# A change to a kernel

A Trainium2 kernel in Tile. Each change is traced through the code before it is run; then its result is given, and at the end why.

## The inputs

From the reference program:

~~~python
D_MODEL = 1024
BATCH = 1
SEQ = 512
DEPTH = 2
GRID_W = 64
CTX_LEN = 256
D_MIX = D_MODEL
CONV_W = D_MIX // 4
CONV_GROUPS = 4
CONV_K = 31
GLA_W = D_MIX // 4
GLA_HEADS = 4
GLA_DV = GLA_W // GLA_HEADS
GLA_DK = GLA_DV // 2
GLA_RANK = 16
GLA_GATE_NORM = 16.0
GLA_CHUNK = 64
ATT_W = D_MIX - CONV_W - GLA_W
HEAD_DIM = 64
N_HEADS = ATT_W // HEAD_DIM
N_KV_HEADS = 2
Q_BLOCK = 128
ROPE_BASE = 10000.0
ROT_FREQS = HEAD_DIM // 4
D_FF = 2816
N_MOD = 9
EPS = 1e-6
IN_SIZES = (CONV_W, CONV_W, GLA_HEADS * GLA_DK, GLA_HEADS * GLA_DK, GLA_W, GLA_W,
            GLA_RANK, GLA_RANK, ATT_W, N_KV_HEADS * HEAD_DIM, N_KV_HEADS * HEAD_DIM)
IN_WIDTH = sum(IN_SIZES)
kernel_name = "hymba_style_conv_gla_gqa_macaron_dit"
_drawn_inputs = setup_inputs
def setup_inputs(seed: int = 0) -> dict:
    key = jax.random.key(seed)
    ks = jax.random.split(key, 20)
    nrm = lambda k, shape, s: jax.random.normal(k, shape, jnp.float32) * s
    D = D_MODEL
    return {
        "x": nrm(ks[0], (BATCH, SEQ, D), 1.0),
        "c": nrm(ks[1], (BATCH, D), 1.0),
        "ctx": nrm(ks[2], (BATCH, CTX_LEN, D), 1.0),
        "c_ctx": nrm(ks[3], (D,), 1.0),
        "w_ada": nrm(ks[4], (DEPTH, D, N_MOD * D), 0.5 * D ** -0.5),
        "b_ada": nrm(ks[5], (DEPTH, N_MOD * D), 0.02),
        "g_norm": 1.0 + nrm(ks[6], (DEPTH, 3, D), 0.02),
        "w_ffn_in": nrm(ks[7], (DEPTH, 2, D, 2 * D_FF), D ** -0.5),
        "w_ffn_out": nrm(ks[8], (DEPTH, 2, D_FF, D), D_FF ** -0.5),
        "w_in": nrm(ks[9], (DEPTH, D, IN_WIDTH), D ** -0.5),
        "w_out": nrm(ks[10], (DEPTH, D_MIX, D), D_MIX ** -0.5),
        "w_dw": nrm(ks[11], (DEPTH, CONV_K, CONV_W), CONV_K ** -0.5),
        "b_dw": nrm(ks[12], (DEPTH, CONV_W), 0.02),
        "conv_norm_g": 1.0 + nrm(ks[13], (DEPTH, CONV_W), 0.02),
        "conv_norm_b": nrm(ks[14], (DEPTH, CONV_W), 0.02),
        "w_gla_gate": nrm(ks[15], (DEPTH, 2, GLA_RANK, GLA_HEADS * GLA_DK), GLA_RANK ** -0.5),
        "b_gla_gate": nrm(ks[16], (DEPTH, 2, GLA_HEADS * GLA_DK), 0.1),
        "gla_norm_g": 1.0 + nrm(ks[17], (DEPTH, GLA_HEADS, GLA_DV), 0.02),
        "q_norm_g": 1.0 + nrm(ks[18], (DEPTH, HEAD_DIM), 0.02),
        "k_norm_g": 1.0 + nrm(ks[19], (DEPTH, HEAD_DIM), 0.02),
    }
def setup_inputs(seed=0):
    import zlib
    import numpy as np
    out = dict(_drawn_inputs(seed))
    spreads = {}
    factors = {'ctx': 2.811,
     'g_norm': 6.318,
     'b_dw': 43.465,
     'conv_norm_g': 64.0,
     'conv_norm_b': 64.0,
     'b_gla_gate': 8.0,
     'gla_norm_g': 8.0,
     'q_norm_g': 8.0,
     'k_norm_g': 8.0}
    for name, (base, spread) in spreads.items():
        noise = np.random.default_rng([zlib.crc32(name.encode()), seed]).standard_normal(out[name].shape)
        drawn = base * np.exp(spread * noise) if base else spread * noise
        out[name] = __import__('jax').numpy.asarray(drawn.astype(out[name].dtype))
    for name, factor in factors.items():
        out[name] = (out[name] * factor).astype(out[name].dtype)
    return out
~~~

## The kernel

This version passes the check below. Parts that the changes do not touch are left out, as marked.

~~~python
import collections
import itertools
from contextlib import ExitStack
import concourse.bass as bass
import concourse.tile as tile
from concourse import mybir
from concourse._compat import with_exitstack
F32 = mybir.dt.float32
F32R = mybir.dt.float32r
I32 = mybir.dt.int32
AF = mybir.ActivationFunctionType
ALU = mybir.AluOpType
AX = mybir.AxisListType
PSUM = bass.MemoryType.PSUM
P = 128
D = 1024
KT = D // P
NX = 512
NCT = 256
T = NX + NCT
DEPTH = 2
FT = 22
N_MOD = 9
CONV_K = 31
EPS = 1e-6
TOKW = 416
O_BADA = 0
O_GN = 72
O_WDW = O_GN + 24
O_BDW = O_WDW + 62
O_CNG = O_BDW + 2
O_CNB = O_CNG + 2
O_GLG = O_CNB + 2
O_QN = O_GLG + 2
O_KN = O_QN + 1
CSTS = O_KN + 1
O_WG = CSTS
CSTW = O_WG + 256
G_ID = 0
G_CEN = 128
G_HM = 256
G_SEL = 260
G_UM = 262
G_ONE = 390
G_SEV = 391
GLBS = 394
G_UF = 394
G_UB = G_UF + 128
G_SF = G_UF + 256
G_SB = G_UF + 384
G_COS = G_UF + 512
G_SIN = G_COS + 512
GLBW = G_SIN + 512
SEGX = (0, NX)
SEGC = (NX, NCT)
SLOTS = {"a": 4, "b": 4, "c": 2, "d": 6, "A": 8, "E": 5, "F": 4, "v": 1, "q": 2, "m": 4}
HOLD = 2
ORDER = ['k001k1coos2oo2r', 'k101ock0o2323soro']
PD = [0, 1, 0, 1, 2, 2, 2, 2]
GN = [13, 16, 18, 19, 22, 24]
PC = [0, 1, 0, 1, 1, 1, 1, 0]
TAPS = 16
TP = 0
CP = 6
NS = [1, 4, 5]
APS = 0
FS = [2, 2]
FP = 1
FN = 2
FSTEP = 1
AM = 0
LA = 2
HEADS = 4
RAW = 4
RING = 5
DRAW = 2
DRING = 3
@with_exitstack
def backbone_kernel(ctx: ExitStack, tc: tile.TileContext, xT_d, cT_d, wada_d, w1_d, w2_d, wt_d, wk_d, wo_d,
                    cst_d, glb_d, out_d):
    nc = tc.nc
    const = ctx.enter_context(tc.tile_pool(name="const", bufs=1))
    wp = ctx.enter_context(tc.tile_pool(name="wp", bufs=1))
    sp = ctx.enter_context(tc.tile_pool(name="sp", bufs=1))
    sm = ctx.enter_context(tc.tile_pool(name="sm", bufs=4))
    big = ctx.enter_context(tc.tile_pool(name="big", bufs=2, space=PSUM))
    sml = ctx.enter_context(tc.tile_pool(name="sml", bufs=2, space=PSUM))
    park = ctx.enter_context(tc.tile_pool(name="park", bufs=1, space=bass.MemoryType.DRAM))
    glb = const.tile([P, GLBS], F32, name="glb")
    cst = [const.tile([P, CSTS], F32, name=f"cst{l}") for l in range(DEPTH)]
    mods = [const.tile([P, 2, N_MOD * KT], F32, name=f"mods{l}") for l in range(DEPTH)]
    gs = [const.tile([P, 2, 3 * KT], F32, name=f"gs{l}") for l in range(DEPTH)]
    spad = const.tile([P, 2 * KT + 30], F32, name="spad")
# ... lines 94 to 101 left out
    def slot(tag, name, shape=(P, T), dt=F32):
        return sp.tile(list(shape), dt, tag=tag, name=name, bufs=SLOTS[tag[0]])
    def htiles(g, name, n=T):
        hh = [slot(("aaaacddd"[k]) + g, f"{name}h{k}", (P, n), F32R) for k in range(KT)]
        hl = [slot(("bbbbcddd"[k]) + g, f"{name}l{k}", (P, n), F32R) for k in range(KT)]
        return hh, hl
    def bigt(name):
        return big.tile([P, 1024], F32, tag="big", name=name)
    def smlt(name, shape=(P, 512), tag="sml"):
        return sml.tile(list(shape), F32, tag=tag, name=name, bufs=2 if tag == "sml" else 1)
    def load(src, n=1024):
        r = wp.tile([P, 1024], F32, tag="raw", name="raw", bufs=RAW)
        nc.sync.dma_start(out=r[:, :n], in_=src)
        return r
    def load_half(src):
        r = wp.tile([P, 512], F32, tag="rawd", name="rawd", bufs=DRAW)
        nc.sync.dma_start(out=r[:, :src.shape[1]], in_=src)
        return r
    def unit(src, tag="w"):
        n = src.shape[1]
        w = wp.tile([P, 2, 512], F32R, tag=tag, name=tag, bufs=RING if tag == "w" else DRING)
        split(w[:, 0, :n], w[:, 1, :n], src)
        return w[:, 0], w[:, 1]
    def load_split(src, n=512):
        r = load(src, 2 * n)
        u = [unit(r[:, i * n:(i + 1) * n], ("w", "wd")[i]) for i in range(2)]
        return lambda k: tuple(v[:, k % 4 * P:(k % 4 + 1) * P] for v in u[k // 4])
    def split(hi, lo, src):
        nc.scalar.copy(out=hi, in_=src)
        nc.vector.tensor_tensor(out=lo, in0=src, in1=hi.bitcast(F32), op=ALU.subtract)
    def rsqrt(v, n):
        y = sm.tile([P, 12], F32, tag="rsq_y", name="rsq_y")[:, :n]
        nv = sm.tile([P, 12], F32, tag="rsq_n", name="rsq_n")[:, :n]
        a = sm.tile([P, 12], F32, tag="rsq_a", name="rsq_a")[:, :n]
# ... lines 136 to 145 left out
    def ada_out(l, m, ks, nv, src):
        n = len(ks)
        c = m * KT + ks[0]
        for v in range(nv):
            d = mods[l][:, v, c:c + n]
            nc.vector.tensor_tensor(out=d, in0=src(v), in1=cst[l][:, O_BADA + c:O_BADA + c + n], op=ALU.add)
            if m % 3 == 1:
                e = (m // 3) * KT + ks[0]
                nc.vector.scalar_tensor_tensor(out=gs[l][:, v, e:e + n], in0=d, scalar=1.0,
                                               in1=cst[l][:, O_GN + e:O_GN + e + n], op0=ALU.add, op1=ALU.mult)
            elif m in (2, 8):
                nc.vector.tensor_scalar(out=d, in0=d, scalar1=0.5, scalar2=None, op0=ALU.mult)
    def ada(l, todo):
        work = [(m, half, b) for m in todo for half in range(2) for b in range(2)]
        def fetch(m, half, b):
            rs = [slot("m", "adaw", (P, 512)) for _ in range(4)]
            for k, r in enumerate(rs):
                nc.sync.dma_start(out=r, in_=wada_d[l, m, 4 * b + k, :, half * 512:(half + 1) * 512])
            return rs
        nxt = fetch(*work[0])
        yield
        for i, (m, half, b) in enumerate(work):
            nv = 1 if l == DEPTH - 1 and m >= 5 else 2
            if b == 0:
                ps = smlt("adaps", tag="ao")
            for k, r in enumerate(nxt):
                nc.tensor.matmul(out=ps[32 * k:32 * k + 32, :], lhsT=spad[:, 2 * (4 * b + k):][:, :32], rhs=r, start=b == 0,
                                 stop=b == 1, skip_group_check=True, tile_position=(0, 32 * k))
            if i + 1 < len(work) and b == 0:
                nxt = fetch(*work[i + 1])
            if b == 1:
# ... lines 177 to 182 left out
                for s in range(4):
                    nc.tensor.matmul(out=ps[:, 2 * s:2 * s + 2], lhsT=a[:, s * P:(s + 1) * P], rhs=sev,
                                     start=True, stop=True, skip_group_check=True)
                ada_out(l, m, range(4 * half, 4 * half + 4), nv, lambda v: ps[:, v:8:2])
            yield
    def ada_first(l):
# ... lines 189 to 196 left out
        for m in (1, 0):
            ps = smlt("adaps", tag=("ao", "pj")[m])
            for k in range(KT):
                for half in range(2):
                    r = slot(next(tags), "adaw", (P, 512))
                    nc.sync.dma_start(out=r, in_=wada_d[l, m, k, :, half * 512:(half + 1) * 512])
                    for s in range(4):
                        c = 2 * (4 * half + s)
                        nc.tensor.matmul(out=ps[:, c:c + 2], lhsT=r[:, s * P:(s + 1) * P], rhs=sc[:, k, :],
                                         start=(k == 0 and c == 0), stop=(k == KT - 1), skip_group_check=True)
            ada_out(l, m, range(KT), 2, lambda v: ps[:, v:2 * KT:2])
            yield
    def chain(*gens):
        for g in gens:
            yield from g
    def advance(gen, n=1):
        for _ in range(n):
            if next(gen, StopIteration) is StopIteration:
                return
    xt = [None] * KT
    class Stats:
        def __init__(self):
            self.acc = {}
            self.last = {}
            self.n = collections.Counter()
        def square(self, seg, k):
            t0, n = seg
            self.n[t0] += 1
            if self.n[t0] == 1:
                self.acc[t0] = slot("m", "acc", (P, 512))
                nc.scalar.activation(out=self.acc[t0][:, :n], in_=xt[k][:, t0:t0 + n], func=AF.Square)
                return False
            s = slot("m", "sq", (P, 512))
            nc.scalar.activation(out=s[:, :n], in_=xt[k][:, t0:t0 + n], func=AF.Square)
            if self.n[t0] < KT:
                nc.vector.tensor_tensor(out=self.acc[t0][:, :n], in0=self.acc[t0][:, :n], in1=s[:, :n], op=ALU.add)
                return False
            self.last[t0] = s
            return True
        def spread(self, seg):
            t0, n = seg
            nt = n // P
            srcs = [self.acc[t0][:, :n], self.last[t0][:, :n]]
            st = bigt("st")
            self.rb = rb = st[:, 512:1024]
            for i, src in enumerate(srcs):
                for t in range(nt):
                    nc.tensor.matmul(out=st[:, t:t + 1], lhsT=src[:, t * P:(t + 1) * P], rhs=ones,
                                     start=(i == 0 and t == 0), stop=(i == len(srcs) - 1 and t == nt - 1), skip_group_check=True)
            var = sm.tile([P, 4], F32, tag="var", name="var")
            nc.vector.tensor_scalar(out=var[:, :nt], in0=st[:, :nt], scalar1=1.0 / D, scalar2=EPS,
                                    op0=ALU.mult, op1=ALU.add)
            r = rsqrt(var[:, :nt], nt)
            yield
            for t in range(nt):
                nc.tensor.transpose(out=rb[:, t * P:(t + 1) * P], in_=r[:, t:t + 1].to_broadcast([P, P]),
                                    identity=ident)
            yield
    class Norm(Stats):
        def __init__(self, l, j, g):
            super().__init__()
            self.l, self.j, self.g = l, j, g
            self.hh = None
            self.pending = iter(())
        def feed(self, seg, k, j):
            done = self.square(seg, k)
            if seg == SEGX:
                advance(self.pending, PD[j])
            if done:
                advance(self.pending, KT)
                self.pending = self.finish(seg)
                if seg == SEGX:
                    advance(self.pending, KT + 2)
        def finish(self, seg):
            l, j = self.l, self.j
            t0, n = seg
            v = 0 if t0 < NX else 1
            if self.hh is None:
                self.hh, self.hl = htiles(self.g, "n")
            yield from self.spread(seg)
            rb = self.rb
            for k in range(KT):
                a = slot("F", "nrm")
                hi, lo = self.hh[k][:, t0:t0 + n], self.hl[k][:, t0:t0 + n]
                shift = mods[l][:, v, 3 * j * KT + k:3 * j * KT + k + 1]
                nc.vector.scalar_tensor_tensor(out=a[:, :n], in0=xt[k][:, t0:t0 + n],
                                               scalar=gs[l][:, v, j * KT + k:j * KT + k + 1], in1=rb[:, :n],
                                               op0=ALU.mult, op1=ALU.mult)
                nc.scalar.activation(out=hi, in_=a[:, :n], func=AF.Identity, bias=shift)
                nc.vector.scalar_tensor_tensor(out=lo, in0=a[:, :n], scalar=shift, in1=hi.bitcast(F32), op0=ALU.add,
                                               op1=ALU.subtract)
                yield
    class Combos(Stats):
        TAGS = {"b": ["a2"] * 4 + ["b2"] * 4, "13": ["d2"] * 4 + ["c1"] * 2 + ["d1"] * 2, "24": ["a1"] * 4 + ["b1"] * 4,
                "22": ["d1"] * 4}
        def __init__(self, l, j, nh, room):
            super().__init__()
            self.l, self.j, self.nh, self.w = l, j, nh, nh + 2
            self.r = slot("v", "rinv", (P, 2, self.w))
            nc.gpsimd.memset(self.r[:, :, nh:], 1.0)
            self.pending = iter(())
            self.x = {n: [None] * 4 for n in ("11", "21", "22", "T1", "T2", "T3", "T4")}
            self.b, self.room = {}, ("F", room)
            self.have = collections.Counter()
        def half(self, h):
            return (h * self.nh, self.nh)
        def parts(self, h):
            a, b = h * self.nh, (h + 1) * self.nh
            return [(t, n, v) for t, n, v in ((a, min(b, NX) - a, 0), (max(a, NX), b - max(a, NX), 1)) if n > 0]
        def feed(self, h, k, j):
            done = self.square(self.half(h), k)
            advance(self.pending)
            l, nh = self.l, self.nh
            i, p = divmod(k, 4)
            if (h, p) not in self.b:
                self.b[h, p] = slot(self.room[h], f"h{h}", (P, 2, self.w))
            a = self.b[h, p]
            for t, n, v in self.parts(h):
                o = t - h * nh
                nc.scalar.activation(out=a[:, i, o:o + n], in_=xt[k][:, t:t + n], func=AF.Copy,
                                     scale=gs[l][:, v, self.j * KT + k:self.j * KT + k + 1])
            c = 3 * self.j * KT + k
            nc.scalar.copy(out=a[:, i, nh:], in_=mods[l][:, v, c:c + 1].to_broadcast([P, 2]))
            self.have[h, p] += 1
            if self.have[h, p] == 2:
                self.combine(h, p)
            if done:
                self.pending = chain(self.pending, self.factors(h))
        def factors(self, h):
            yield from self.spread(self.half(h))
            nc.scalar.copy(out=self.r[:, h, :self.nh], in_=self.rb[:, :self.nh])
            yield
        def pair(self, name, src, tags, p, names):
            hi = slot(tags[2 * p], name + "h", (P, 2, self.w), F32R)
            lo = slot(tags[2 * p + 1], name + "l", (P, 2, self.w), F32R)
            split(hi, lo, src)
            for e, n in enumerate(names):
                self.x[n][p] = hi[:, e], lo[:, e]
        def combine(self, h, p):
            a = self.b[h, p]
            if h == 0:
                self.pair("xb", a, self.TAGS["b"], p, ("11", "21"))
                return
            b = self.b[0, p]
            t = slot("E", "t13", (P, 2, self.w))
            nc.vector.tensor_tensor(out=t[:, 0], in0=a[:, 0], in1=b[:, 0], op=ALU.subtract)
            nc.gpsimd.tensor_tensor(out=b[:, 0], in0=a[:, 1], in1=t[:, 0], op=ALU.subtract)
            nc.vector.tensor_tensor(out=t[:, 1], in0=a[:, 1], in1=a[:, 0], op=ALU.subtract)
            nc.gpsimd.tensor_tensor(out=b[:, 1], in0=b[:, 1], in1=b[:, 0], op=ALU.subtract)
            self.pair("xt", t, self.TAGS["13"], p, ("T1", "T3"))
            c = slot(self.TAGS["22"][p], "x22", (P, 2, self.w), F32R)
            split(c[:, 0], c[:, 1], a[:, 1])
            self.x["22"][p] = c[:, 0], c[:, 1]
            self.pair("xt", b, self.TAGS["24"], p, ("T2", "T4"))
    def mm3(outs, w, m, segs, first, last):
        for o, (t0, n) in zip(outs, segs):
            nc.tensor.matmul(out=o, lhsT=w[0], rhs=m[0][:, t0:t0 + n], start=first, stop=False)
        for o, (t0, n) in zip(outs, segs):
            nc.tensor.matmul(out=o, lhsT=w[0], rhs=m[1][:, t0:t0 + n], start=False, stop=False)
        for o, (t0, n) in zip(outs, segs):
            nc.tensor.matmul(out=o, lhsT=w[1], rhs=m[0][:, t0:t0 + n], start=False, stop=last)
    def add_gated(l, mod, d, seg, o):
        t0, n = seg
        for a, b, v in ((t0, min(t0 + n, NX), 0), (max(t0, NX), t0 + n, 1)):
            if b > a:
                x = xt[d][:, a:b]
                nc.vector.scalar_tensor_tensor(out=x, in0=o[:, a - t0:b - t0],
                                               scalar=mods[l][:, v, mod * KT + d:mod * KT + d + 1],
                                               in1=x, op0=ALU.mult, op1=ALU.add)
    def plan():
        last = FT // 2 - 1
        seq = [("h1", f) for f in range(HEADS)] + [("h2", f) for f in range(HEADS)]
        downs = collections.deque(("d", c, d) for c in range(last - 1) for d in range(KT))
        late = []
        def add(f, r):
            seq.append(("p", f, r))
            seq.extend(late)
            late.clear()
        for c in range(last + 1):
            fs = (2 * c, 2 * c + 1)
            prods = [r for r in range(7) if 2 * c >= HEADS or r > 1]
            if c in (0, last):
                for r in prods:
                    for f in fs:
                        add(f, r)
                        if downs and r == 0:
                            seq.append(downs.popleft())
                late += [("g", f) for f in fs]
                continue
            for f in fs:
                for r in prods:
                    add(f, r)
                    if r in (3, 5, 0 if 2 * c >= HEADS else 6) or r == 2 and f > 2:
                        seq.append(downs.popleft())
                late.append(("g", f))
        return seq + late
    PLAN = plan()
    class Feed:
        def __init__(self, l, i):
            self.units = collections.deque()
            self.free = 0
            self.src = self.ups(l, i)
            self.dunits = collections.deque()
            self.dsrc = self.downs(l, i)
        def fill(self, n):
            for _ in range(n):
                u = next(self.src, None)
                if u is None:
                    self.free += 1
                else:
                    self.units.append(u)
        def dfill(self, n):
            for _ in range(n):
                u = next(self.dsrc, None)
                if u is not None:
                    self.dunits.append(u)
        def get(self, n):
            return [self.units.popleft() for _ in range(n)]
        def dget(self, n):
            return [self.dunits.popleft() for _ in range(n)]
        def downs(self, l, i):
            lo, hi = slice(0, 512), slice(512, 1024)
            groups = [(fs, c) for n in range(FT // 2 - 2) for fs in [(2 * n, 2 * n + 1)] for c in (lo, hi)]
            groups = [(f, c) for fs, c in groups for f in fs] + [(f, lo) for f in range(FT - 4, FT - 1)]
            load = lambda n: load_half(w2_d[l, i, groups[n][0], :, groups[n][1]])
            r = [load(n) for n in range(DRAW)]
            for n in range(len(groups)):
                u = unit(r.pop(0), "wd")
                if n + DRAW < len(groups):
                    r.append(load(n + DRAW))
                yield u
        def ups(self, l, i):
            lo, hi = slice(0, 512), slice(512, 1024)
            pool = lambda out, a, b, op=ALU.subtract: nc.gpsimd.tensor_tensor(out=out, in0=a, in1=b, op=op)
            raws, s1 = {}, {}
            loads = [("h", f) for f in range(HEADS)] + [("u", f) for f in range(FT)]
            made = itertools.count()
            def stage(n):
                while len(raws) <= n and len(raws) < len(loads):
                    kind, f = loads[len(raws)]
                    raws[kind, f] = [load(w1_d[l, i, f])] + ([load(w1_d[l, i, FT + f])] if kind == "u" else [])
            def sums(f):
                if f >= FT or f in s1:
                    return
                ra, ru = raws["u", f]
                s1[f] = slot("q", "s1", (P, 512))
                pool(s1[f], ru[:, lo], ru[:, hi], ALU.add)
                pool(ru[:, lo], ra[:, lo], ru[:, lo])
                if f < HEADS:
                    pool(ra[:, lo], s1[f], ra[:, lo])
                    pool(ra[:, hi], ra[:, hi], ra[:, lo])
            def one(f, r):
                ra, ru = raws["u", f]
                if r == 0:
                    u = unit(ra[:, lo])
                    pool(ra[:, lo], s1[f], ra[:, lo])
                elif r == 1:
                    u = unit(ra[:, hi])
                    pool(ra[:, hi], ra[:, hi], ra[:, lo])
                else:
                    u = unit({2: s1[f], 3: ra[:, lo], 4: ru[:, lo], 5: ra[:, hi], 6: ru[:, hi]}[r])
                return u
            stage(HEADS - 1)
            for item in PLAN:
                if item[0] == "h1":
                    yield unit(raws["h", item[1]][0][:, lo])
                elif item[0] == "h2":
                    yield unit(raws["h", item[1]][0][:, hi])
                    if item[1] == 1:
                        stage(HEADS)
                    elif item[1] == 3:
                        stage(HEADS + 1)
                        sums(0)
                        sums(1)
                elif item[0] == "p":
                    f, r = item[1:]
                    if f > 1 and r == (2 if f < HEADS else 0):
                        stage(HEADS + f + (f < FT - 1))
                    sums(f)
                    yield one(f, r)
                    if r == 4 and f % 2 == 1 and f + 2 == FT - 1:
                        stage(HEADS + f + 1)
                        sums(f + 1)
                    elif r == 4 and f > 1 and f + 1 < FT:
                        sums(f + 1)
            rs = []
            for n, (f, c) in enumerate([(FT - 1, lo)] + [(f, hi) for f in range(FT - 4, FT)]):
                rs.append(load(w2_d[l, i, f, :, c], 512))
                if n:
                    yield unit(rs.pop(0)[:, :512])
            yield unit(rs.pop(0)[:, :512])
    ends_of = {}
    def ffn(l, i, cb, segs, fill, after, feed, nxt):
        j = 2 * i
        nh, wd = cb.nh, cb.w
        x = cb.x
        rf = [cb.r[:, h] for h in range(2)]
        n1 = [(a - nh, n, v) for a, n, v in cb.parts(1)]
        ends = ends_of[l, i]
        held = [0]
        def release(n):
            feed.fill(held[0])
            held[0] = n
        def prod(o, b, start):
            (hi, lo), = feed.get(1)
            for p in range(4):
                ws = slice(p * P, (p + 1) * P)
                for e, (w, m) in enumerate(((hi, b[p][0]), (hi, b[p][1]), (lo, b[p][0]))):
                    nc.tensor.matmul(out=o, lhsT=w[:, ws], rhs=m, start=start and p == 0 and e == 0,
                                     stop=p == 3 and e == 2, skip_group_check=True)
            release(1)
        add = lambda out, a, b: nc.vector.tensor_tensor(out=out, in0=a, in1=b, op=ALU.add)
# ... lines 509 to 515 left out
        def tick():
            ticks[0] += 1
            n, first = ticks[0], 2 * HEADS + 8
            if n <= first:
                n = early * n // first
            else:
                n = min(steps, early + (steps - early) * (n - first) // 190)
            advance(fill[0], n - ticks[1])
            ticks[1] = n
        class Up:
            def __init__(self, f, e, banks):
                self.f, self.banks = f, banks
                self.y = slot("F", "upy", (P, 2, wd))
                self.z = slot("F", "upz", (P, 2, wd))
                self.own = e is None
                self.v0 = self.y[:, 0] if e is None else e[:, 1]
                if e is not None:
                    nc.scalar.copy(out=banks[0], in_=e[:, 0])
            def product(self, r):
                a, b, c, d = self.banks
                y, z, v0 = self.y, self.z, self.v0
                o, name = ((a, "11"), (b, "21"), (d, "T1"), (a, "T2"), (a, "T3"), (c, "22"), (a, "T4"))[r]
                prod(o, x[name], r in (0, 2))
                if r == 0:
                    nc.scalar.copy(out=b, in_=a)
                elif r == 1:
                    mul(v0, b, rf[0])
                elif r == 2:
                    nc.scalar.copy(out=z[:, 1], in_=d)
                    if b is not None and self.own:
                        silu(v0[:, :nh], v0[:, nh:nh + 1])
                elif r == 3:
                    add(c, a, z[:, 1])
                elif r == 4:
                    add(z[:, 1], a, z[:, 1])
                    mul(z[:, 1], z[:, 1], rf[1])
                elif r == 5:
                    mul(y[:, 1], c, rf[1])
                else:
                    for t, n, v in n1:
                        silu(y[:, 1, t:t + n], (y[:, 1] if v else v0)[:, nh:nh + 1])
                    mul(z[:, 0], a, rf[0])
                    gate(z[:, 0, :nh], z[:, 0, nh:nh + 1], v0[:, :nh])
                    for t, n, v in n1:
                        gate(z[:, 1, t:t + n], z[:, v, nh:nh + 1], y[:, 1, t:t + n])
            def pair(self):
                t = ("E", "c2", "E", "d2")[self.f % 4]
                gh = slot(t, "gh", (P, 2, nh), F32R)
                gl = slot(t, "gl", (P, 2, nh), F32R)
                split(gh, gl, self.z[:, :, :nh])
                return tuple(v.rearrange("p a n -> p (a n)") for v in (gh, gl))
        def down_seg(w, g, d, seg, tag):
            o = smlt("dn", tag=tag)
            ds = slice(d % 4 * P, (d % 4 + 1) * P)
            for q in range(len(w)):
                mm3([o[:, :seg[1]]], (w[q][0][:, ds], w[q][1][:, ds]), g[q], [seg], q == 0, q == len(w) - 1)
            add_gated(l, 3 * j + 2, d, seg, o)
        flip = itertools.cycle(["sml", "pj", "sml"])
        w = [None]
        def down(g, d):
            if d % 4 == 0:
                w[0] = feed.dget(2)
            for seg in segs:
                down_seg(w[0], g, d, seg, next(flip))
            if d % 4 == 3:
                feed.dfill(2)
        def tail(g):
            release(0)
            w = [feed.dget(3) + feed.get(1), feed.get(4)]
            for e, seg in enumerate(ends):
                for n, d in enumerate(range(KT) if e == 0 else (4, 5, 0, 6, 1, 7, 2, 3)):
                    down_seg(w[d // 4], g, d, seg, ("sml", "pj", "sml", "ao")[d % 4])
                    if nxt is not None and e == 1 and n == 6:
                        nxt.fill(RING)
                    after(seg, d, n)
        with tc.manual_schedule():
            feed.dfill(DRING)
            head = {}
            t0 = bigt("up")
            for f in range(HEADS):
                o = t0[:, :wd] if f == 3 else smlt("up", tag=("sml", "sml", "pj")[f])[:, :wd]
                e = slot(("c2", "c2", "d2", "d2")[f], "head", (P, 2, wd))
                head[f] = e, o
                prod(o, x["11"], True)
                nc.scalar.copy(out=e[:, 0], in_=o)
                if f == 0:
                    advance(cb.pending)
                tick()
            for f in range(HEADS):
                e, o = head[f]
                prod(o, x["21"], False)
                mul(e[:, 1], o, rf[0])
                silu(e[:, 1, :nh], e[:, 1, nh:nh + 1])
                if f == HEADS - 2:
                    advance(cb.pending, 2)
                tick()
            advance(cb.pending, 2 * KT)
            t1 = bigt("up")
            main = [t[:, c:c + wd] for t in (t0, t1) for c in (0, 512)]
            def mark(banks):
                for o in banks:
                    nc.tensor.matmul(out=o, lhsT=x["11"][0][0][:, :P], rhs=x["11"][0][0], start=True, stop=True,
                                     skip_group_check=True)
            mark(main)
            g, ups = {}, {}
            turn = 0
            for item in PLAN[2 * HEADS:]:
                kind, f, *r = item
                if kind == "p":
                    if f not in ups:
                        if f in (1, FT - 1):
                            banks = [smlt("upb", tag=t)[:, :wd] for t in ("sml", "sml", "pj", "ao")[:3 + (f > 1)]]
                            mark(banks)
                            banks[1:1] = [None] * (f == 1)
                        else:
                            banks = [main[n] for n in ((0, 2, 3, 1), (2, 0, 1, 3))[turn % 2]]
                            turn += 1
                        if f == FT - 2:
                            advance(fill[0], 1000)
                        ups[f] = Up(f, head.pop(f)[0] if f in head else None, banks)
                    ups[f].product(r[0])
                    if f < FT - 2:
                        tick()
                elif kind == "g":
                    g[f] = ups.pop(f).pair()
                else:
                    down((g[2 * f], g[2 * f + 1]), r[0])
                    tick()
            tail([g[f] for f in range(FT - 4, FT)])
    PJ = ("pj", "ao")
    SWAP = [(i + 16) % 32 for i in range(32)]
    def col(l, o):
        return cst[l][:, o:o + 1]
    def mix(l, nm, last, gr, new_norm, ends, feed):
        hh, hl = nm.hh, nm.hl
        o_ = "2"
        gB, gC, gG, gD = "d" + o_, "a" + o_, "b" + o_, "c" + o_
        own = [SEGX] if last else [SEGX, SEGC]
        both = [SEGX, SEGC]
        no = sum(n for _, n in own)
        nto = no // P
        def proj(m, segs, evac, step=KT, tag=None):
            w = load_split(wt_d[l, m])
            for seg in segs:
                p = smlt("pj", tag=tag) if tag else pjt("pj")
                for k in range(KT):
                    mm3([p[:, :seg[1]]], w(k), (hh[k], hl[k]), [seg], k == 0, k == KT - 1)
                    if (k + 1) % step == 0 and k < KT - 1:
                        yield
                evac(p[:, :seg[1]], slice(seg[0], seg[0] + seg[1]))
                yield
        def pair(a, b, *more):
            todo = (a, b) + more
            gens = [proj(m, [SEGC, SEGX] if segs == both else segs, ev, 1) for m, segs, ev in todo]
            for g, (_, segs, _) in zip(gens, todo):
                if segs == both:
                    advance(g, KT)
            for _ in range(KT):
                advance(gens[0])
                advance(gens[1])
            for g in gens[2:]:
                advance(g, KT)
        flip = itertools.count()
        solo = []
        def pjt(name):
            return smlt(name, tag=PJ[1 if solo else next(flip) % 2])
        def run(gen):
            for _ in gen:
                pass
        def stats(src, nt, st):
            st = st[:, :16].rearrange("p (t h) -> p t h", h=2)
            for t in range(nt):
                nc.tensor.matmul(out=st[:, t, :], lhsT=src[:, t * P:(t + 1) * P], rhs=sel2, start=True, stop=True)
            return st
        def inv_rms(st, nt):
            var = sm.tile([P, 12], F32, tag="var12", name="var12")
            nc.vector.tensor_scalar(out=var[:, :2 * nt], in0=st[:, :nt, :].rearrange("p t h -> p (t h)"),
                                    scalar1=1.0 / 64, scalar2=EPS, op0=ALU.mult, op1=ALU.add)
            return rsqrt(var[:, :2 * nt], 2 * nt)
        def spread(r, nt):
            rb = bigt("spread")
            w = slot("F", "rexp", (P, 12, 64))
            nc.scalar.copy(out=w[:, :2 * nt, :], in_=r.unsqueeze(2).to_broadcast([P, 2 * nt, 64]))
            wv = w.rearrange("p a b -> p (a b)")
            for t in range(nt):
                nc.tensor.transpose(out=rb[:, t * P:(t + 1) * P], in_=wv[:, t * P:(t + 1) * P], identity=ident)
            return rb
        pk = park.tile([P, KT, T], F32, name=f"park{l}", tag=f"park{l}")
        for k in range(KT):
            nc.sync.dma_start(out=pk[:, k, :no], in_=xt[k][:, :no])
        csn = wp.tile([P, 1024], F32, tag="raw", name="csn", bufs=RAW)
# ... lines 707 to 720 left out
        def conv_in(c):
            sg = slot(gG, "sg")
            cv.append(slot("E", "cacc"))
            def ev_gate(p, s, sg=sg):
                nc.scalar.activation(out=sg[:, s], in_=p, func=AF.Sigmoid)
            def ev_val(p, s, sg=sg, c=c):
                dst = hx[c][:, 15:15 + NX] if s.start == 0 else hc[:, c, 15:15 + NCT]
                nc.vector.tensor_tensor(out=dst, in0=sg[:, s], in1=p, op=ALU.mult)
            return (4 + c, own, ev_gate), (2 + c, own, ev_val)
# ... lines 730 to 736 left out
        def ev_k(p, s):
            nc.scalar.activation(out=kx[:, s], in_=p, func=AF.Copy, scale=col(l, O_KN))
            nc.scalar.activation(out=tmp[:, s], in_=p, func=AF.Square)
# ... lines 740 to 743 left out
        nc.gpsimd.memset(gT[32:64, :], 1.0)
        tb = [bigt("tok") for _ in range(2)]
        tp = [tb[t // 2][:, 512 * (t % 2):512 * (t % 2) + TOKW] for t in range(4)]
        tp += [smlt("tok", tag=g)[:, :TOKW] for g in ("pj", "ao")]
        for i in range(4):
            r = load(wk_d[l, i], 2 * TOKW)
            wu = [unit(r[:, q * TOKW:(q + 1) * TOKW], ("w", "wd")[q]) for q in range(2)]
            for t in range(6):
                ts = slice(t * P, (t + 1) * P)
# ... lines 753 to 758 left out
        for t in range(6):
# ... lines 760 to 762 left out
            gk = sm.tile([P, 32], F32, tag="gk", name="gk")
# ... lines 764 to 767 left out
        def vtok(t):
            return vt[t // 3][:, t % 3, :]
# ... lines 770 to 772 left out
        for i in range(2):
            z = bigt("z")
            for t in range(3):
                nc.tensor.matmul(out=z[:, 256 * t:256 * t + 256], lhsT=gT[:, (3 * i + t) * P:(3 * i + t + 1) * P],
# ... lines 777 to 779 left out
            nc.scalar.activation(out=u, in_=u, func=AF.Exp, scale=-1.0)
            zs.append((z, u))
        for i, (z, u) in enumerate(zs):
            lv = la[i].rearrange("p t c -> p (t c)")
            nc.scalar.activation(out=u, in_=u, func=AF.Ln, bias=1.0)
            nc.vector.scalar_tensor_tensor(out=lv, in0=z[:, :T], scalar=0.0, in1=u, op0=ALU.min, op1=ALU.subtract)
        def lat(t, d):
            return la[t // 3][:, t % 3, d * P:(d + 1) * P]
        kend = [slot(gB, f"kend{i}", (P, 3, 2, P)) for i in range(2)]
        for i in range(2):
            ep = bigt("ep")
            for t in range(3):
                for d in range(2):
# ... lines 793 to 802 left out
        for d in range(2):
            bp = bigt("bp")
            for t in range(6):
                nc.tensor.matmul(out=bp[:, t * P:(t + 1) * P], lhsT=lat(t, d), rhs=uf[d], start=True, stop=True)
            e = slot("F", "eplus")
            nc.scalar.activation(out=e, in_=bp[:, :T], func=AF.Exp)
            dc = sm.tile([P, 12], F32, tag=f"dec{d}", name=f"dec{d}", bufs=1)
            nc.scalar.copy(out=dc, in_=e.rearrange("p (n c) -> p n c", c=64)[:, :, 63 if d == 0 else 0])
            dec.append(dc)
            q_ = slot("A", f"qe{d}")
            nc.vector.tensor_tensor(out=q_[:, :no], in0=qT[:, :no], in1=e[:, :no], op=ALU.mult)
            qe.append(q_)
            k_ = slot("A", f"ke{d}")
            nc.scalar.activation(out=k_[:, :no], in_=bp[:, :no], func=AF.Exp, scale=-1.0)
            nc.vector.tensor_tensor(out=k_[:, :no], in0=kT[:, :no], in1=k_[:, :no], op=ALU.mult)
            ke.append(k_)
        order = [list(range(8, 12)) + list(range(0, 8)), list(range(11, 7, -1)) + list(range(7, -1, -1))]
        start = []
        for d in range(2):
# ... lines 822 to 830 left out
            for i, n in enumerate(order[d][:11]):
# ... lines 832 to 837 left out
                st_[order[d][i + 1]] = s_[:, i, :]
            start.append(st_)
        attm = [slot("m", f"attm{d}", (P, 4, 64)) for d in range(2)]
        for d in range(2):
            nc.gpsimd.memset(attm[d], 0.0)
        oT = [slot(gD, f"oT{a}") for a in range(2)]
        for t in range(nto):
            ap_ = (smlt("ap") if APS else bigt("ap"))[:, :512].rearrange("p (d h i) -> p d h i", d=2, h=4)
            qb = []
            for d in range(2):
                q_ = slot("q" if d == 0 else gC, "qblk", (P, 4, P))
                nc.gpsimd.tensor_tensor(
                    out=q_, in0=qe[d][:, t * P:(t + 1) * P].unsqueeze(1).to_broadcast([P, 4, P]),
                    in1=hm.unsqueeze(2).to_broadcast([P, 4, P]), op=ALU.mult)
                qb.append(q_)
                for c in range(2):
                    cs = slice(64 * c, 64 * c + 64)
                    nc.tensor.matmul(out=ap_[cs, d], lhsT=ke[d][:, t * P + 64 * c:t * P + 64 * c + 64],
                                     rhs=q_[:, :, cs], start=True, stop=True, skip_group_check=True)
                nc.vector.copy_predicated(out=attm[d], mask=um[d].bitcast(I32).unsqueeze(1).to_broadcast([P, 4, 64]),
                                          data=ap_[:, d])
            o = bigt("go").rearrange("p (c x) -> p c x", c=2)[:, :, :P].rearrange("p c (a i) -> p c a i", a=2)
            first = set()
            for d in range(2):
                for h in range(4):
                    r, a = 64 * (h % 2), h // 2
                    for c in range(2):
# ... lines 865 to 868 left out
                        first.add((r, c))
            todo = [(d, c) for d in range(2) for c in range(2) if start[d][2 * t + c] is not None]
            for i, (d, c) in enumerate(todo):
                for r in range(2):
# ... lines 873 to 877 left out
        def gla_norm():
            rs = []
            for a in range(2):
                sq = slot("F", "osq")
                nc.scalar.activation(out=sq[:, :no], in_=oT[a][:, :no], func=AF.Square)
                rs.append(inv_rms(stats(sq, nto, pjt("ost")), nto))
                yield
            for a in range(2):
# ... lines 886 to 888 left out
                for t0, n in own:
                    rb = pjt("orb")
                    for t in range(n // P):
                        nc.tensor.transpose(out=rb[:, t * P:(t + 1) * P], in_=wv[:, t0 + t * P:t0 + (t + 1) * P],
                                            identity=ident)
                    o = oT[a][:, t0:t0 + n]
                    nc.vector.scalar_tensor_tensor(out=o, in0=o, scalar=col(l, O_GLG + a), in1=rb[:, :n],
                                                   op0=ALU.mult, op1=ALU.mult)
                yield
        def gate(a):
            def ev_r(p, s):
                sr = slot("F", "sr", (P, 512))
                n = s.stop - s.start
                nc.scalar.activation(out=sr[:, :n], in_=p, func=AF.Silu)
                nc.vector.tensor_tensor(out=oT[a][:, s], in0=oT[a][:, s], in1=sr[:, :n], op=ALU.mult)
            run(proj(6 + a, own, ev_r))
        def rope(x, sh):
            nc.vector.stream_shuffle(out=sh[:, :NX], in_=x[:, :NX], mask=SWAP)
            nc.gpsimd.tensor_tensor(out=sh[:, :NX], in0=sh[:, :NX], in1=sin, op=ALU.mult)
            nc.gpsimd.tensor_tensor(out=x[:, :NX], in0=x[:, :NX], in1=cos, op=ALU.mult)
            nc.vector.tensor_tensor(out=x[:, :NX], in0=x[:, :NX], in1=sh[:, :NX], op=ALU.add)
        def copy_rows(dst, d0, src, s0, n):
            nc.sync.dma_start(out=dst[d0:d0 + 64, :n].bitcast(F32), in_=src[s0:s0 + 64, :n].bitcast(F32))
        K2, Q2, NRQ = [], {}, {}
        def keys_():
# ... lines 914 to 917 left out
            for t0, n in both:
                rb = pjt("krb")
                for t in range(n // P):
                    nc.tensor.transpose(out=rb[:, t * P:(t + 1) * P], in_=tmp[:, t0 + t * P:t0 + (t + 1) * P],
                                        identity=ident)
                nc.vector.tensor_tensor(out=kx[:, t0:t0 + n], in0=kx[:, t0:t0 + n], in1=rb[:, :n], op=ALU.mult)
            rope(kx, tmp)
            split(kh, kl, kx)
            for e in range(2):
                K2.append([])
                for s in (kh, kl):
                    t_ = slot(gC, "kdup", dt=F32R)
                    for g in range(2):
                        copy_rows(t_, 64 * g, s, 64 * e, T)
                    K2[e].append(t_)
            yield
        def queries(m, step=KT):
# ... lines 935 to 937 left out
            def ev_q(p, s):
                nc.scalar.activation(out=x[:, s], in_=p, func=AF.Copy, scale=col(l, O_QN))
                nc.scalar.activation(out=tmp[:, s], in_=p, func=AF.Square)
# ... lines 941 to 947 left out
            NRQ[m] = sm.tile([P, 12], F32, tag=f"rq{m}", name=f"rq{m}", bufs=1)
# ... lines 949 to 952 left out
            for e in range(2):
                t_ = slot(gB, "qst2", dt=F32R)
                copy_rows(t_, 0, qh, 64 * e, no)
                copy_rows(t_, 64, ql, 64 * e, no)
                Q2[m].append(t_)
            yield
        kg, gg = keys_(), gla_norm()
# ... lines 960 to 972 left out
        def mixed():
            for t, s in zip((mh, ml), htiles(gr, "m")):
                t.extend(s)
            for a in range(2):
                split(mh[2 + a][:, :no], ml[2 + a][:, :no], oT[a][:, :no])
# ... lines 978 to 1017 left out
        def keys(t):
            ks = both if t < 4 else [SEGC]
            return ks, ks[0][0], sum(n for _, n in ks)
        def scores(m, t, e):
            ks, k0, nk = keys(t)
            if (t, e) == (0, 0):
                sums[m] = sm.tile([P, 12], F32, tag="sums", name="sums", bufs=2)
# ... lines 1025 to 1033 left out
            mn = sm.tile([P, 1], F32, tag="mn", name="mn")
# ... lines 1035 to 1098 left out
        def fill_q(i):
            if not fq:
                return
            for _ in range(FN):
                if next(fq[0][1], StopIteration) is StopIteration:
                    del fq[0]
                    if not fq:
                        solo.clear()
                        mixed()
                    return
# ... lines 1109 to 1132 left out
        def out_seg(w, d, h):
            t0, n = seg = ends[h]
            o = smlt("op", tag=("pj", "ao")[d % 2] if h else "sml")
            for k in range(KT):
                mm3([o[:, :n]], w(k), (mh[k], ml[k]), [seg], k == 0, k == KT - 1)
            add_gated(l, 5, d, seg, o)
            nx.feed(h, d, 0)
# ... lines 1140 to 1155 left out
    cb = Combos(0, 0, T // 2, "E")
# ... lines 1157 to 1178 left out
        cb = mix(l, nxt, last, "1", lambda: Combos(l, 2, NX // 2 if last else T // 2, "E"),
                 [(0, NX // 2), (NX // 2, NX // 2)] if last else halves, feeds[l, 1])
        if not last:
            lazy = []
            def after(seg, d, j):
                if not lazy:
                    lazy.append(Combos(l + 1, 0, T // 2, "b1"))
                lazy[0].feed(int(seg[0] > 0), d, j)
# ... lines 1187 to 1189 left out
            def store(seg, d, j):
                t0, n = seg
                nc.sync.dma_start(out=out_d[:, d, t0:t0 + n], in_=xt[d][:, t0:t0 + n])
            ffn(l, 1, cb, [SEGX], none, store, feeds[l, 1], None)
def _layout(inputs):
# ... lines 1195 to 1220 left out
    for l in range(DEPTH):
# ... lines 1222 to 1227 left out
        c[:, O_QN] = np.tile(g["q_norm_g"][l], 2)
        c[:, O_KN] = np.tile(g["k_norm_g"][l], 2)
# ... lines 1230 to 1240 left out
    half = (i[:, None] // 64) == (i[None, :] // 64)
# ... lines 1242 to 1261 left out
def kernel(**inputs):
# ... lines 1263 to 1267 left out
    for name, a in _layout(inputs).items():
        arrays[f"in_{name}_dram"] = a
        args.append(nc.dram_tensor(f"in_{name}_dram", a.shape, mybir.dt.from_np(a.dtype), kind="ExternalInput").ap())
    args.append(nc.dram_tensor("out_0_dram", (P, KT, NX), F32, kind="ExternalOutput").ap())
# ... lines 1272 to 1277 left out
~~~

## The check

Each version is built for the chip and then run in the instruction-level simulator with its race detector on. The run must end, and the outputs must be finite and agree with the reference within bounds. A version can fail by a data race, a semaphore race, a deadlock, NaN or inf, wrong values, a read of memory that it has not written, or a refusal by the build. The simulator fills memory that was never written with NaN and refuses most reads of bytes that still belong to an earlier tile. Tile gives a tile its slot at its first write; tiles of one tag take their slots in the order in which the code first writes them, while other ready work may be reordered; a deadlock over slots is found when the kernel is built. The race detector takes semaphore waits and drains, with what follows from them, as order. Queue order serves between TensorE's matmuls and transposes, except in the row-tile case below; on another engine it does not order a compute instruction's write after an earlier compute instruction's read, whatever the distance. It also counts as data races, when nothing orders them, two engines on one PSUM bank and 32-partition quadrant, reads included; two matmuls from different row tiles of one tiling mode into one bank and quadrant; and two Pool instructions in which different Q7 cores both read or both write the same 16 partitions, the cores being counted from each operand's start partition. A wait on an engine's compute instruction covers its earlier compute instructions. Most reads of SBUF or PSUM bytes last written under another tensor's name are refused, padding included.

## Change 1, to the kernel above

~~~diff
--- before.py
+++ after.py
@@ -294,7 +294,7 @@
             self.l, self.j, self.nh, self.w = l, j, nh, nh + 2
             self.r = slot("v", "rinv", (P, 2, self.w))
             nc.gpsimd.memset(self.r[:, :, nh:], 1.0)
-            self.pending = iter(())
+            self.factor = [self.factors(h) for h in range(2)]
             self.x = {n: [None] * 4 for n in ("11", "21", "22", "T1", "T2", "T3", "T4")}
             self.b, self.room = {}, ("F", room)
             self.have = collections.Counter()
@@ -304,8 +304,10 @@
             a, b = h * self.nh, (h + 1) * self.nh
             return [(t, n, v) for t, n, v in ((a, min(b, NX) - a, 0), (max(a, NX), b - max(a, NX), 1)) if n > 0]
         def feed(self, h, k, j):
-            done = self.square(self.half(h), k)
-            advance(self.pending)
+            if self.square(self.half(h), k) and h == 0:
+                advance(self.factor[0])
+            elif h and self.n[0] == KT:
+                advance(self.factor[0])
             l, nh = self.l, self.nh
             i, p = divmod(k, 4)
             if (h, p) not in self.b:
@@ -320,8 +322,6 @@
             self.have[h, p] += 1
             if self.have[h, p] == 2:
                 self.combine(h, p)
-            if done:
-                self.pending = chain(self.pending, self.factors(h))
         def factors(self, h):
             yield from self.spread(self.half(h))
             nc.scalar.copy(out=self.r[:, h, :self.nh], in_=self.rb[:, :self.nh])
@@ -461,11 +461,13 @@
                 if item[0] == "h1":
                     yield unit(raws["h", item[1]][0][:, lo])
                 elif item[0] == "h2":
-                    yield unit(raws["h", item[1]][0][:, hi])
+                    u = unit(raws["h", item[1]][0][:, hi])
+                    if item[1] == 0:
+                        stage(HEADS)
+                    yield u
                     if item[1] == 1:
-                        stage(HEADS)
+                        stage(HEADS + 1)
                     elif item[1] == 3:
-                        stage(HEADS + 1)
                         sums(0)
                         sums(1)
                 elif item[0] == "p":
@@ -598,18 +600,17 @@
                 head[f] = e, o
                 prod(o, x["11"], True)
                 nc.scalar.copy(out=e[:, 0], in_=o)
-                if f == 0:
-                    advance(cb.pending)
+                if f == 2:
+                    advance(cb.factor[0], 3)
                 tick()
             for f in range(HEADS):
                 e, o = head[f]
                 prod(o, x["21"], False)
                 mul(e[:, 1], o, rf[0])
                 silu(e[:, 1, :nh], e[:, 1, nh:nh + 1])
-                if f == HEADS - 2:
-                    advance(cb.pending, 2)
+                if f == 1:
+                    advance(cb.factor[1])
                 tick()
-            advance(cb.pending, 2 * KT)
             t1 = bigt("up")
             main = [t[:, c:c + wd] for t in (t0, t1) for c in (0, 512)]
             def mark(banks):
@@ -634,6 +635,8 @@
                             advance(fill[0], 1000)
                         ups[f] = Up(f, head.pop(f)[0] if f in head else None, banks)
                     ups[f].product(r[0])
+                    if item == ("p", 1, 2):
+                        advance(cb.factor[1], 2)
                     if f < FT - 2:
                         tick()
                 elif kind == "g":
~~~

### Trace

1. The hunks, in order.
- `Combos.__init__`: `self.pending` goes; `self.factor` becomes a list of two generators, one per half.
- `feed`: `factor[0]` is advanced once when half 0 completes, then once per feed of half 1. The old `chain(self.pending, self.factors(h))` goes.
- `ups`: `stage(HEADS)` moves from after "h2" 1 to inside "h2" 0, and `stage(HEADS + 1)` from "h2" 3 to "h2" 1. This touches tag "raw" (4 slots) and the sync queue.
- `ffn` head: `factor[0]` gets 3 advances at f == 2 of the first loop, and `factor[1]` gets one at f == 1 of the second. `advance(cb.pending, 2 * KT)` before `t1 = bigt("up")` goes.
- `ffn` main loop: two advances of `factor[1]` after item ("p", 1, 2). This touches tag "big" (PSUM) and `cb.r[:, 1]`.

2. Does building generators in `__init__` run anything too soon? `factors` is a generator function, so `self.half(h)` and `self.spread` run only at the first advance. `self.acc` and `self.last` are read inside `spread` at that time. Closed.

3. Do half 0's stages still all run? `square` returns True for h = 0 at its eighth feed, and stage 1 (the `st` matmuls, `var`, `rsqrt`) runs. The first half 1 feed runs the transposes into `rb`, the second runs `nc.scalar.copy(out=self.r[:, h, :self.nh], ...)`, and later advances exhaust the generator. For h = 1 the first condition is False, even at completion, so the `elif` runs. If half 1 had been fed before half 0 finished, `self.n[0] == KT` holds the advance back. The `advance(cb.factor[0], 3)` at f == 2 closes any remainder before `mul(e[:, 1], o, rf[0])`. Closed.

4. `self.rb` is one attribute shared by both halves. Can half 1 overwrite it while half 0 still needs it? `factor[0]` is exhausted by f == 2 of the first loop, and `factor[1]` starts at f == 1 of the second. The shared name is safe.

5. Is `rf[1]` written before use? Its first readers are `mul(z[:, 1], z[:, 1], rf[1])` in product 4 and `mul(y[:, 1], c, rf[1])` in product 5. The plan for c = 0 has prods 2..6, alternating f = 0 and 1: (0,2), (1,2), (0,3), (1,3), (0,4). The two advances after (1,2) give the transposes and then the copy, ahead of (0,4). The order of data is right.

6. Now the raw tiles. `stage(HEADS - 1)` loads four heads, filling RAW = 4. "h2" 0 then splits head 0's upper half, which is the last read of that tile. `stage(HEADS)` loads ("u", 0) as two raw tiles, `ra` and `ru`. The first takes head 0's slot. The second needs head 1's slot, whose last reader is the split of "h2" 1, traced only later. The same happens at "h2" 1: `stage(HEADS + 1)` asks for two more slots while heads 2 and 3 have not been split a second time. The allocation now runs ahead of its release in the code.

7. Does that alone close a cycle? The waiting instruction is a DMA on the sync queue, and the release comes from `nc.scalar.copy` and a VectorE subtract on data already loaded. The fifth unit fills the w ring (RING = 5), so the next split waits for the first head product to free a slot. That product needs `x["11"]`, already made. Of the units, the first head products read only "w" ones. This is likely a stall, not a cycle. If tracing order governed slots globally, it would hang. Where the first fills occur in `mix` is left out. This stays possible only.

8. Next the PSUM tag "big": `bufs=2`, each tile [P, 1024] fp32, 4 KiB, two banks, four banks in all. Pool `sml` has "sml" twice, "pj" once and "ao" once, four more banks. The Trainium skill's PSUM page gives 8 banks of 2 KiB per partition, so no third "big" tile fits anywhere.

9. First writes of "big" in the first ffn before the change: st0 in the feeds, st1 at f == 0 of the head (`advance(cb.pending)`), and t0 at f == 3 through `o = t0[:, :wd] if f == 3`. Then all of st1's work ended in the `advance` calls, the last being `advance(cb.pending, 2 * KT)`, and only then did `mark(main)` write t1. Slots: st0 A, st1 B, t0 A after st0 is released, t1 B after st1 is released.

10. After the change: st0 is finished by f == 2, t0 takes a slot at f == 3, and st1 takes the other at f == 1 of the second loop, when stage 1 writes `st[:, t:t + 1]`. st1 is not finished there: its `rb = st[:, 512:1024]` is still to be written by the transposes and read by the copy into `r[:, 1]`. Both now lie in the two advances after ("p", 1, 2).

11. Between them stands `t1 = bigt("up")`, then `main = [t[:, c:c + wd] for t in (t0, t1) for c in (0, 512)]` and `mark(main)`. `mark` runs a matmul onto each of the four banks, the third and fourth being t1's. So t1's first write comes before the loop over `PLAN[2 * HEADS:]` begins, thus before ("p", 1, 2).

12. Is t0 free by then? `mark(main)` also writes t0, `head[3]` holds its bank, and t0 stays in `main` for later Ups. Not released. So t0, st1 and t1 are live together over two slots.

13. Could work be reordered so that st1 finishes first? Its transposes depend only on `r` and `ident`, so a free scheduler might lift them over the marks. But this code is inside `with tc.manual_schedule():`, and both the marks and the transposes are TensorE instructions. In written order, the mark on t1 waits for st1's release; that release needs the later transposes and the ScalarE copy, and the transposes are behind the mark on the same queue. That is a cycle. The product (0,2) before them is behind the mark as well.

14. Does this hold in every ffn call? Any call through `ffn` with a Combos passes this path with `wd` columns; neither a layer nor a segment condition guards it. The first ffn already meets it, whatever its `nh`.

15. Weighing: the data order in steps 3 to 5 closes, and step 6's early loads are at most a second hazard of the same kind. The three live "big" tiles over two slots are certain under the written order, and the build looks for slot deadlocks before any value is computed. The only way past it is a scheduler that reorders within the manual block. The forecast is a deadlock: t1's marking matmul waits on st1, whose remaining transposes and copy follow it.

Verdict before the run: it deadlocks (chance of passing: 5 in 100).

### Result

The version deadlocked.

~~~text
DeadlockException: Deadlock detected!
Tile adaw_868 (needed by I-872, InstDMACopy from kernel.py::163) is waiting for a slot of tag 'm' of pool 'sp' (bufs=4); all of that tag's slots are held by adaw_744, adaw_745, adaw_746, adaw_747.
Tile up_769 (needed by I-772, InstMatmult from kernel.py::618) is waiting for a slot of tag 'big' of pool 'big' (bufs=2); all of that tag's slots are held by st_697, up_559.
If the tiles on a line above must be live at the same time, raise bufs= for their tag or give some of them another tag.
  line 1275, in kernel: with tile.TileContext(nc) as tc:
~~~

## Trying a fix

Steps 10 to 13 found it: `up_769` is `t1`, written by the mark `I-772`; `st_697` is half 1's unfinished statistics and `up_559` is `t0`. A repair can mark `t1` after `st_697` ends. `adaw_868` likely waits behind the same stall.

~~~diff
--- before.py
+++ after.py
@@ -618,5 +618,5 @@
                     nc.tensor.matmul(out=o, lhsT=x["11"][0][0][:, :P], rhs=x["11"][0][0], start=True, stop=True,
                                      skip_group_check=True)
-            mark(main)
+            mark(main[:2])
             g, ups = {}, {}
             turn = 0
@@ -638,4 +638,5 @@
                     if item == ("p", 1, 2):
                         advance(cb.factor[1], 2)
+                        mark(main[2:])
                     if f < FT - 2:
                         tick()
~~~

Products (0,2) and (1,2) use only `t0` and small tiles. The copy into `r[:, 1]` then frees `st`, so `t1` is marked in its slot before `add(c, a, z[:, 1])` of (0,3), and two big tiles suffice. Later calls may still stall: `stage(HEADS)` now queues a raw load that waits for the split of "h2" 1, and half 1's sums hold two "m" slots longer. These unseen orders keep the odds moderate. Chance of passing: 62 in 100.

The patched version passed the check.

The run confirms that two "big" slots suffice once the third and fourth banks are marked after half 1's copy, and that neither the earlier `stage` calls nor the longer-held "m" tiles deadlock; the patched version was not run on a chip. The patch cures the fault and keeps every hunk of the change. It gives up only the marking of `t1` before the main loop. No hunk was tested alone.

## Why change 1 failed

The rule is that a tile takes its slot at its first write and keeps it until its last use, so tag "big" with `bufs=2` cannot carry three tiles whose uses overlap, and in a manual schedule a release must not stand behind the write that waits for it. The slot count comes from the code, and the wait from the message. Before the change, the advances of `cb.pending` in the head, the last of them `advance(cb.pending, 2 * KT)`, ran half 1 to its end ahead of `mark(main)`.

On a chip. The build stops while the instructions are being ordered, so no program exists and nothing reaches a chip.

The trace in hindsight. Steps 10 to 13 decided it, and they hold. The "adaw" line of the message was not foreseen; it went away with the other once the marks were moved, which fits a consequence of the blocked mark. Step 7 rested partly on left-out lines of `mix` and stayed open; the patched version keeps the earlier `stage` calls and passes, so those calls do not deadlock.

To carry over. When a generator that holds a slot of a small tag is spread over later points of a manual schedule, list every tile of that tag alive between its first write and last use. Where at a first write the live tiles, the new one included, outnumber the slots, check that the release it waits for does not itself stand behind that write, by queue order or by dependence. The early "raw" loads of step 6 also run ahead of their releases in the code, and they pass.
